# A change to a kernel

A Trainium2 kernel in raw Bass. Each change is traced through the code before it is run; then its result is given, and at the end why.

## The inputs

From the reference program:

~~~python
D_MODEL = 1024
BATCH = 1
SEQ = 256
DEPTH = 1
DEC_BATCH = 8
DEC_SEQ = 4
PAST_LEN = 2048
PAGE_SIZE = 128
D_PLE = 256
EPS = 1e-6
CONV_W = 4
W_LRU = D_MODEL
LRU_BLOCKS = 8
LRU_BW = W_LRU // LRU_BLOCKS
LRU_C = 8.0
D_INNER = 2 * D_MODEL
SSD_HEADDIM = 64
SSD_HEADS = D_INNER // SSD_HEADDIM
SSD_GROUPS = 8
SSD_HPG = SSD_HEADS // SSD_GROUPS
SSD_STATE = 128
SSD_GN = SSD_GROUPS * SSD_STATE
SSD_CONV_DIM = D_INNER + 2 * SSD_GN
SSD_CHUNK = 128
IN_COLS = 2 * W_LRU + D_INNER + SSD_CONV_DIM + SSD_HEADS + 2 * D_MODEL
N_EGROUPS = 4
EXP_PER_GROUP = 4
N_EXPERTS = N_EGROUPS * EXP_PER_GROUP
TOP_K = 2
D_FF_E = 512
kernel_name = 'hybrid_rglru_ssd_hmoe_step'
~~~

The reference program's inputs, by name, type and shape:

~~~text
x_prompt: float32 [1, 256, 1024]
x_sample: float32 [8, 4, 1024]
state_lru_h: float32 [1, 8, 1024]
state_lru_conv: float32 [1, 8, 3, 1024]
state_ssd: float32 [1, 8, 32, 64, 128]
state_ssd_conv: float32 [1, 8, 3, 4096]
p_prompt: float32 [1, 1, 256, 256]
p_sample: float32 [1, 8, 4, 256]
g_mix: float32 [1, 1024]
w_in: float32 [1, 1024, 10272]
lru_conv_w: float32 [1, 4, 1024]
lru_conv_b: float32 [1, 1024]
lru_wa: float32 [1, 8, 128, 128]
lru_ba: float32 [1, 1024]
lru_wx: float32 [1, 8, 128, 128]
lru_bx: float32 [1, 1024]
lru_lambda: float32 [1, 1024]
ssd_conv_w: float32 [1, 4, 4096]
ssd_conv_b: float32 [1, 4096]
ssd_dt_bias: float32 [1, 32]
ssd_A_log: float32 [1, 32]
ssd_D: float32 [1, 32]
ssd_norm_g: float32 [1, 2048]
w_br_lru: float32 [1, 1024, 1024]
w_br_ssd: float32 [1, 2048, 1024]
w_out: float32 [1, 1024, 1024]
g_ffn: float32 [1, 1024]
w_router_g: float32 [1, 1024, 4]
b_router_g: float32 [1, 4]
w_router_e: float32 [1, 1024, 16]
b_router_e: float32 [1, 16]
w1: float32 [1, 16, 1024, 512]
w3: float32 [1, 16, 1024, 512]
w2: float32 [1, 16, 512, 1024]
w_ple_proj: float32 [1, 256, 1024]
g_ple: float32 [1, 1024]
g_ple_gate: float32 [1, 1024]
w_ple_gate: float32 [1, 1024, 1024]
g_final: float32 [1024]
~~~

## The kernel

This version passes the check below. Parts that the changes do not touch are left out, as marked.

~~~python
from contextlib import ExitStack
import numpy as np
import concourse.bass as bass
from concourse import mybir
F32 = mybir.dt.float32
F32R = mybir.dt.float32r
I32 = mybir.dt.int32
ALU = mybir.AluOpType
ACT = mybir.ActivationFunctionType
AX = mybir.AxisListType
ds = bass.ds
P = 128
D = 1024
KC = D // P
NP = 256
NB, NT = 8, 4
NS = NB * NT
T = NP + NS
QC = 2
TOK = [(0, P), (P, P), (NP, NS)]
G = 8
H = 32
PAD = 3 + NP + NB * (3 + NT)
SMP = 3 + NP
CVW = PAD - 3
EPS = 1e-6
NE, NEG, EPG, FF = 16, 4, 4, 512
FC = FF // P
S = 64
XSTEPS = (2 * T - 1) // S
CPE = -(-T // S)
TB = 96
TK = [(0, TB), (TB, TB), (2 * TB, TB)]
BT = 4
SB = BT * S
LS = 2 * BT
NPR = 6
RING = 2 * NPR
O_LRU, O_LGATE, O_Z, O_XS = 0, 1024, 2048, 4096
O_B, O_C, O_DT, O_GA, O_GB = 6144, 7168, 8192, 8224, 9248
IN_COLS = 10272
C_SW, C_SB, C_LW, C_NG, C_GMIX, C_GFFN, C_GPLE, C_GPG, C_GFIN, C_LB, C_BA, C_BX, C_LAM, C_END = (
    0, 128, 160, 192, 208, 216, 224, 232, 240, 248, 256, 264, 272, 280)
K_ID, K_TRI, K_NEG, K_TRIS, K_NEGS, K_BM, K_TIE, K_ONE = 0, 128, 256, 384, 416, 448, 456, 460
K_IOTA = 588
K_ER, K_DR, K_LT, K_ROW = (K_IOTA + SB + 16 * i for i in range(4))
K_THR = K_ROW + 1
K_END = K_THR + CPE - 1
# ... lines 49 to 67 left out
class Signal:
    def __init__(self, sem, per=0, credit=0):
        self.sem, self.per, self.credit = sem, per, credit
    def at(self, g, k):
        return g * self.per + (k + self.credit)
class Chain:
    def __init__(self, eng, sem):
        self.eng, self.sem, self.base, self.k, self.g, self.per = eng, sem, 0, 0, 0, 0
    def enter(self, g, per):
        self.base += self.k
        self.g, self.per, self.k = g, per, 0
    def enter_second(self, g, per):
        self.enter(g, per)
        self.base -= per
    def peel(self, g):
        self.g, self.k = g, 0
    def leave(self, steps):
        assert self.k <= self.per, (self.k, self.per)
        self.base += (steps - 1) * self.per + self.k
        self.g, self.per, self.k = 0, 0, 0
    def __call__(self, ins):
        self.k += 1
        ins.then_inc(self.sem, 1)
        self.eng.wait_ge(self.sem, self.g * self.per + (self.base + self.k))
    def tell(self, ins, sig, k):
        ins.then_inc(sig.sem, 1)
        self.eng.wait_ge(sig.sem, sig.at(self.g, k))
    def step(self, ins, steps, name):
        ins.then_inc(steps.sem, 1)
        self.eng.wait_ge(steps.sem, steps.at(name))
class Steps:
    def __init__(self, sem, names):
        self.sem, self.names = sem, list(names)
    def at(self, name):
        return self.names.index(name) + 1
def build(nc, a):
    with ExitStack() as ctx:
        def sb(name, shape):
            return ctx.enter_context(nc.sbuf_tensor(name, shape, F32))
        def sem(name):
            return ctx.enter_context(nc.semaphore(name))
        def sig(name, per=0, credit=0):
            return Signal(sem(name), per, credit)
        bank = [ctx.enter_context(nc.psum_tensor(f"bank{i}", [P, 512], F32)) for i in range(8)]
        bP, bT, bCB, bCU, bY, bYO = bank[0:2], bank[2], bank[3], bank[4], bank[5:7], bank[7]
        NSLOT = 12
        mixer, moe = ExitStack(), ExitStack()
        def sbm(name, shape):
            return mixer.enter_context(nc.sbuf_tensor(name, shape, F32))
        def sbe(name, shape, dt=F32):
            return moe.enter_context(nc.sbuf_tensor(name, shape, dt))
        wb = sb("wb", [P, 6, KC, P])
        wr = sb("wr", [P, KC, 20])
        cst = sb("cst", [P, K_END])
        par = sb("par", [P, C_END])
        xT = sb("xT", [P, KC, T])
        over_hT = ExitStack()
        hT = over_hT.enter_context(nc.sbuf_tensor("hT", [P, KC, T], F32))
        over_hT.close()
        hTR = ctx.enter_context(nc.sbuf_tensor("hTR", [P, KC, T], F32R))
# ... lines 128 to 138 left out
        TT = sb("TT", [P, T])
# ... lines 140 to 142 left out
        steps = ctx.enter_context(nc.sbuf_tensor("steps", [1, NE + XSTEPS + 1], I32))
        whi = [mixer.enter_context(nc.sbuf_tensor(f"whi{i}", [P, D], F32R)) for i in range(2)]
        wlo = [mixer.enter_context(nc.sbuf_tensor(f"wlo{i}", [P, D], F32R)) for i in range(2)]
        over_arena = ExitStack()
        arena = over_arena.enter_context(nc.sbuf_tensor("arena", [P, 7616], F32))
        over_arena.close()
        arenaR = mixer.enter_context(nc.sbuf_tensor("arenaR", [P, 7616], F32R))
# ... lines 150 to 152 left out
        h_hi = mixer.enter_context(nc.sbuf_tensor("h_hi", [P, KC, T], F32R))
        h_lo = mixer.enter_context(nc.sbuf_tensor("h_lo", [P, KC, T], F32R))
# ... lines 155 to 158 left out
        TM = sbm("TM", [P, 3, 3, H])
        cumT = sbm("cumT", [H, T])
        pads = [sbm(f"pad{i}", [P, PAD]) for i in range(5)]
        cv = [sbm(f"cv{i}", [P, PAD]) for i in range(2)]
        xbc = [sbm(f"xbc{i}", [P, T + 2 * NS * (i < 3)]) for i in range(4)]
# ... lines 164 to 169 left out
        sprev = sbm("sprev", [P, 256])
# ... lines 171 to 173 left out
        br_lo = smalls.enter_context(nc.sbuf_tensor("br_lo", [P, 24, T], F32R))
# ... lines 175 to 183 left out
        AB = sbe("AB", [P, 2, 3])
# ... lines 185 to 191 left out
        br_hi = halves.enter_context(nc.sbuf_tensor("br_hi", [P, 24, T], F32R))
# ... lines 193 to 207 left out
        def wblk(s_):
            return wb[:, s_] if s_ < 6 else wb2[:, (s_ - 4) % 6]
        def wflat(s_):
            return wblk(s_).rearrange("p a b -> p (a b)")
        def wpair(m):
            if m < 3:
                return wb[:, 2 * m:2 * m + 2].rearrange("p u a b -> p (u a b)")
            if m < NPR:
                at = (2 * m - 4) % 6
                return wb2[:, at:at + 2].rearrange("p u a b -> p (u a b)")
            return (wb3a[:, m - NPR] if m < 8 else wb3[:, m - 8]).rearrange("p u a b -> p (u a b)")
        Sin = arena[:, 0:2048].rearrange("p (j b n) -> p j b n", j=2, b=NB)
        Snew = arena[:, 2048:4096].rearrange("p (j b n) -> p j b n", j=2, b=NB)
        sT = arena[:, 4096:5120].rearrange("p (b n) -> p b n", b=NB)
        Bm = arenaR[0:3 * NS, 5120:6144].rearrange("p (b n) -> p b n", b=NB)
        Dg = arenaR[0:2 * H, 6144:7296].rearrange("p (h t) -> p h t", h=4)
# ... lines 224 to 253 left out
        XB = [0, 1, 2, 4, 5, 6, 7, 0]
        EB = [0, 1, 2, 4, 5, 6]
        R4 = [bT, bCB, bCU, bYO]
        bX, bG, bGT, bE = bank[0], bank[2], bank[3], bank[4]
        BACK = [bank[1], bank[5], bank[6], bank[7]]
        BR = UP = [(bP[0], bP[1]), (bY[0], bY[1])]
        BR_LO = [0, 4, 5, 1, 2, 3]
        def rv(o, n, pat=None, **kw):
            w = rt[:, o:o + n]
            return w.rearrange(pat, **kw) if pat else w
# ... lines 264 to 281 left out
        sin_landed, state_out = sem("sin_landed"), sem("state_out")
        pe_pro = Steps(sem("pe_pro"), [f"x{k}" for k in range(KC)] + ["par", "hist", "rms", "dt", "atok", "cum", "tm"])
        act_pro = Steps(sem("act_pro"), [f"sq{k}" for k in range(KC)] + ["rs", "A"] + [f"hh{k}" for k in range(KC)] + ["z", "ln", "dte"])
        dve_pro = Steps(sem("dve_pro"), [f"x{k}" for k in range(KC)] + ["par", "hist"] + [f"hT{k}" for k in range(KC)]
                        + ["hl", "ax", "u", "soft", "aT", "atok", "cum", "dteT", "tm"])
        dve_ch, act_ch, pool_ch = sem("dve_ch"), sem("act_ch"), sem("pool_ch")
        w_large, w_small = sig("w_large", 10), sig("w_small", 10)
        projected = sig("projected", 10, 2)
        proj_free = sig("proj_free", 10, 2)
        pad_hist = sig("pad_hist", 5)
        conv_done = sig("conv_done", 5, 5)
        stashed = sig("stashed", 5, 5)
        silu_done = sig("silu_done", 4, 4)
        y_done = sig("y_done", 1, 1)
        T_ready, T_free = sig("T_ready", 9), sig("T_free", 9, 1)
        CU_ready, CU_free = sig("CU_ready", 6, 3), sig("CU_free", 6, 1)
        CB_ready, CB_free = sig("CB_ready", 2), sig("CB_free", 1, 1)
        Y_ready, Y_free = sig("Y_ready", 3), sig("Y_free", 3, 1)
        YO_ready, YO_free = sig("YO_ready", 1, 1), sig("YO_free", 1, 1)
        diff_ready = sig("diff_ready", 2)
        dg_ready = sig("dg_ready", 1)
        SN = [(bCU, CU_ready, CU_free, 5), (bT, T_ready, T_free, 9), (bCU, CU_ready, CU_free, 6), (bY[0], Y_ready, Y_free, 3)]
# ... lines 304 to 308 left out
        stack_hi, stack_lo = sig("stack_hi", 2), sig("stack_lo", 2)
        sdec_ready = sig("sdec_ready", 2)
        lru_act = sig("lru_act", 1)
        m2_ready = sig("m2_ready", 1)
# ... lines 313 to 342 left out
        LAST = [bank[i] for i in (0, 5, 6, 7, 2, 3, 1, 4)]
        GB = [bank[0], bank[5]]
        OUT = [bank[i] for i in (7, 2, 3, 1, 4, 6)]
# ... lines 346 to 370 left out
        BLOCKS = [(O_XS, 256), (O_XS + 128, 256), (O_B, 128), (O_C, 128), (O_LRU, 128),
                  (O_Z, 256), (O_Z + 128, 256), (O_LGATE, 128), (O_GA, 128), (O_GB, 128)]
        def branch_blocks(eng, split):
            with eng.Fori(0, 3) as i:
                for s in range(6):
                    split(i, s, (s + 2) % 6)
            for s in range(4):
                split(3, s, s + 2)
        block = ctx.enter_context(nc.Block())
        @block.sync
        def _(sp_):
# ... lines 382 to 402 left out
            def load(s, dst, src):
                if nload[s] > 0:
                    sp_.wait_ge(used[s], nload[s])
                eng.dma_start(dst, src).then_inc(landed[s], 16)
                nload[s] += 1
# ... lines 408 to 424 left out
            with sp_.Fori(1, G) as g:
# ... lines 426 to 439 left out
                for j in range(2):
                    eng.dma_start(st_out[ds((g - 1) * 256 + j * P, P)], Snew[:, j]).then_inc(state_out, 16)
            def branch(j, o, free):
                for s, src in ((o, w_lru[:, :, ds(j * P, P)]), (o + 1, w_ssd[:, 0:8, ds(j * P, P)]),
                               (o + 2, w_ssd[:, 8:16, ds(j * P, P)])):
                    free(s)
                    eng.dma_start(wblk(s), src).then_inc(landed[s], 16)
            def last_step(s):
                if s < 5:
                    sp_.wait_ge(w_small.sem, w_small.at(G, s - 4))
# ... lines 450 to 453 left out
            for j in range(2):
                eng.dma_start(st_out[7 * 256 + j * P:7 * 256 + (j + 1) * P], Snew[:, j]).then_inc(state_out, 16)
            sp_.wait_ge(lru_tail.sem, lru_tail.at(G - 1, 2))
            sp_.wait_ge(state_out, 16 * 3 * G + 1)
# ... lines 458 to 461 left out
                def split_before(s):
                    sp_.wait_ge(b_small.sem, b_small.at(i, s + 1 - 6))
# ... lines 464 to 475 left out
            def expert_pair(i, e):
                if i < 4:
                    w, h = (w1, w3)[i % 2], i // 2
                    return w[e, :, 4 * h:4 * h + 4, :]
                return w2[e, :, 2 * (i - 4):2 * (i - 4) + 2, :]
            def pair_load(m, src):
                n = src.shape[1]
                eng.dma_start(wpair(m).rearrange("p (k f) -> p k f", k=n), src).then_inc(w_land[m], 16)
# ... lines 484 to 494 left out
            def pair_free(q, j, i):
                sp_.wait_ge(w_free.sem, w_free.at(q, 4 * j + (i // 2 + 1 if i < 4 else i - 1)))
# ... lines 497 to 527 left out
        def _(pool):
# ... lines 529 to 533 left out
            with pool.Fori(0, G) as g:
                ch.enter(g, 5)
                for i, (src, at) in enumerate(((cstS, 2 * g), (cstS, 2 * g + 1), (cstS, g + 16), (cstS, g + 24), (cstL, g))):
                    pool.wait_ge(conv_done.sem, g * 5 + (i + 1))
                    pool.wait_ge(stashed.sem, g * 5 + (i + 1))
                    v = pads[i][:, SMP:PAD].rearrange("p (b r) -> p b r", r=7)[:, :, 0:3]
# ... lines 540 to 543 left out
                for i, (dst, at) in enumerate(((stS, 2 * g), (stS, 2 * g + 1), (stS, g + 16), (stS, g + 24), (stL, g))):
                    pool.wait_ge(proj_free.sem, proj_free.at(g, i + 1))
                    ch(eng.tensor_copy(dst[:, 0:3, ds(at, 1)].rearrange("p r o -> p (r o)"), pads[i][:, NP:NP + 3]))
                    v = pads[i][:, SMP:PAD].rearrange("p (b r) -> p b r", r=7)[:, :, 4:7]
# ... lines 548 to 567 left out
                for j in range(2):
# ... lines 569 to 571 left out
                    dec = ex[:, j, P + NT - 1:P + NS:NT]
                    ch.tell(eng.tensor_tensor(Snew[:, j], Sin[:, j], dec.unsqueeze(2).to_broadcast([P, NB, P]), ALU.mult), sdec_ready, j + 1)
            ch.leave(G)
            pool.wait_ge(br_small.sem, br_small.at(0, 6))
# ... lines 576 to 585 left out
        def _(act):
# ... lines 587 to 597 left out
            act.wait_ge(pe_pro.sem, pe_pro.at("rms"))
            ch(act_f(rsP[:], bCB[:, 0:T], ACT.Ln, bias=EPS, scale=1.0 / D))
            ch.step(act_f(rsP[:], rsP[:], ACT.Exp, scale=-0.5), act_pro, "rs")
            act.wait_ge(d_small, 48)
            ch.step(act_f(Acol, hc[:, 1:2], ACT.Exp), act_pro, "A")
# ... lines 603 to 605 left out
            def large(g, b):
                act.wait_ge(landed[b % 10 % 5], g * 32 + 16 * (1 + b // 5))
                act_f(whi[b % 2][:], wflat(b % 10 % 5), ACT.Copy).then_inc(w_large.sem, 1)
            large(0, 0)
            large(0, 1)
            act.sem_inc(proj_free.sem, 2)
            act.wait_ge(dve_pro.sem, dve_pro.at("ax"))
            ch.step(act_f(sp[2], sp[1], ACT.Exp, scale=-1.0), act_pro, "z")
            act.wait_ge(dve_pro.sem, dve_pro.at("u"))
            ch.step(act_f(sp[4], sp[3], ACT.Ln), act_pro, "ln")
            act.wait_ge(dve_pro.sem, dve_pro.at("dteT"))
            ch.step(act_f(dteT, dteT, ACT.Exp), act_pro, "dte")
            act.sem_inc(silu_done.sem, 4)
            act.sem_inc(T_free.sem, 1)
            act.sem_inc(CB_free.sem, 1)
            def samples(v):
                return v.rearrange("p (b t) -> p b t", t=NT)
            def new_tokens(v, r0):
                return v[:, SMP:PAD].rearrange("p (b r) -> p b r", r=7)[:, :, r0:r0 + NT]
            def evac(g, i):
                act.wait_ge(projected.sem, projected.at(g, i + 1))
                large(g, i + 2)
                n = i % 10
                act.wait_ge(conv_done.sem, conv_done.at(g, i + 1 - 5 if i < 10 else n + 1))
                act.wait_ge(stashed.sem, stashed.at(g, i + 1 - 5 if i < 10 else n + 1))
                ch(act_f(pads[n][:, 3:SMP], bP[n % 2][:, 0:NP], ACT.Copy))
                ch.tell(act_f(new_tokens(pads[n], 3), samples(bP[n % 2][:, NP:T]), ACT.Copy), proj_free, i + 1)
            def root(g):
                act_f(rsg, rsg, ACT.Sqrt, bias=EPS, scale=1.0 / 256).then_inc(rs_ready.sem, 1)
            def group(g, first, last):
                def silu(i):
                    act.wait_ge(conv_done.sem, conv_done.at(g, i + 1))
                    ch(act_f(xbc[i][:, 0:NP], cv[i % 2][:, 0:NP], ACT.Silu))
                    if i < 3:
                        ch.tell(act_f(xbc[i][:, NP:NP + 3 * NS].rearrange("p (r b t) -> p r b t", r=3, t=NT),
                                      new_tokens(cv[i % 2], 0).unsqueeze(1).to_broadcast([P, 3, NB, NT]), ACT.Silu), silu_done, i + 1)
                    else:
                        ch.tell(act_f(samples(xbc[i][:, NP:T]), new_tokens(cv[i % 2], 0), ACT.Silu), silu_done, i + 1)
                def decay(c):
                    act.wait_ge(masked.sem, masked.at(g, c + 1))
                    t = tw[:, c, :] if c < 2 else tws[:]
                    ch.tell(act_f(t, t, ACT.Exp), decay_ready, c + 1)
                def raw(i, dst):
                    act.wait_ge(projected.sem, projected.at(g, i + 1))
                    large(g, i + 2)
                    ch.tell(act_f(dst, bP[i % 2][:, 0:T], ACT.Copy), proj_free, i + 1)
                def from_T(k, dst, n):
                    act.wait_ge(T_ready.sem, T_ready.at(g, k))
                    ch.tell(act_f(dst, bT[:, 0:n], ACT.Copy), T_free, k)
# ... lines 655 to 663 left out
                for j in range(2):
                    act.wait_ge(projected.sem, projected.at(g, 6 + j))
                    large(g, 7 + j)
                    if j == 0:
                        act.wait_ge(lru_tail.sem, lru_tail.at(g, 0))
                    ch.tell(act_f(zs[:, j, :], bP[(5 + j) % 2][:, 0:T], ACT.Silu), proj_free, 6 + j)
                act.wait_ge(Y_ready.sem, Y_ready.at(g, 1))
                ch(act_f(rr[:], bY[0][:, 0:T], ACT.Sigmoid, bias=par[:, ds(g + C_BA, 1)]))
                ch.tell(act_f(ii[:], bY[1][:, 0:T], ACT.Sigmoid, bias=par[:, ds(g + C_BX, 1)]), Y_free, 1)
                ch(act_f(TT[:], rr[:], ACT.Tanh, scale=kc2[:, 1, ds(g, 1)]))
                ch.tell(act_f(aS[:], rr[:], ACT.Exp, scale=kc2[:, 0, ds(g, 1)]), lru_act, 1)
                def decay_rows(c):
                    n = TOK[c][1]
                    act.wait_ge(diff_ready.sem, diff_ready.at(g, c))
                    for h in range(2):
                        p = slice(64 * h, 64 * h + 64)
                        ins = act_f(ex[p, :, P * (c - 1):P * (c - 1) + n],
                                    bCU[p, 0:4 * n].rearrange("p (j h q) -> p j h q", j=2, h=2)[:, :, h, :], ACT.Exp)
                    ch.tell(ins, CU_free, c + 1)
                decay(0)
                decay_rows(1)
                raw(7, gl[:])
                decay(1)
                raw(8, ga[:, ds(g, 1), :].rearrange("p o t -> p (o t)"))
                from_T(4, sprev[:], 256)
                decay_rows(2)
                decay(2)
                act.wait_ge(xdte_ready.sem, xdte_ready.at(g, 3))
                act_f(bS, btok[0:3 * NS, 2, :], ACT.Copy).then_inc(stack_hi.sem, 1)
                act_f(xS, xdte[0:3 * NS, 2, :], ACT.Copy).then_inc(stack_hi.sem, 1)
                act.wait_ge(m2_ready.sem, m2_ready.at(g, 1))
                ch.tell(act_f(TT[:], TT[:], ACT.Sqrt), m_ready, 1)
                if not first:
                    root(g)
                from_T(5, sT[:, 0:4, :].rearrange("p b n -> p (b n)"), 512)
                from_T(6, sT[:, 4:8, :].rearrange("p b n -> p (b n)"), 512)
                raw(9, gb[:, ds(g, 1), :].rearrange("p o t -> p (o t)"))
                from_T(7, sT[:, 0:4, :].rearrange("p b n -> p (b n)"), 512)
                from_T(8, sT[:, 4:8, :].rearrange("p b n -> p (b n)"), 512)
                if not last:
                    evac(g, 10)
                ch.tell(act_f(gl[:], gl[:], ACT.Gelu_apprx_tanh), gelu_ready, 1)
                ch(act_f(cv[1][:, 0:1], cv[1][:, 1:2], ACT.Silu))
                act.wait_ge(y_done.sem, y_done.at(g, 1))
                ch.tell(act_f(tw[:, :, 0:T], yb[:, ds(2 * g, 2), :], ACT.Square), sq_ready, 1)
                if not last:
                    evac(g, 11)
                act.wait_ge(CB_ready.sem, CB_ready.at(g, 2))
                ch.tell(act_f(rsg, bCB[:, 0:T], ACT.Copy), CB_free, 1)
            evac(0, 0)
            evac(0, 1)
            ch.enter(0, 12)
            group(0, True, False)
            with act.Fori(1, G - 1) as g:
                ch.enter_second(g, 12)
                group(g, False, False)
            ch.peel(G - 1)
# ... lines 721 to 730 left out
            def branch_large(i, s, slot):
                act.wait_ge(landed[slot], i * 16 + 16 * (2 * G * (slot < 5) + (s + 2) // 6 + 1))
                act.wait_ge(b_done.sem, b_done.at(i, s + 1))
                act_f(whi[s % 2][:], wflat(slot), ACT.Copy).then_inc(b_large.sem, 1)
            branch_blocks(act, branch_large)
            act.wait_ge(gates_ready, 2)
            def square_x2(j):
                act.wait_ge(dve_mid.sem, dve_mid.at(f"x2_{j}"))
                ch.step(act_f(sq[:, j, :], xT[:, j, :], ACT.Square, scale=1.0 / 32), act_mid, f"sqf{j}")
            square_x2(0)
            square_x2(1)
# ... lines 742 to 757 left out
            act.wait_ge(pe_mid.sem, pe_mid.at("route"))
            ch.step(act_f(rsF[0:TB], bY[0][0:TB, 60:63], ACT.Sqrt, bias=EPS), act_mid, "rsq")
            act.wait_ge(dve_mid.sem, dve_mid.at("rsF"))
            def hi(i):
                c, hf = i // 2, i % 2
                act.wait_ge(pe_mid.sem, pe_mid.at(f"ht{i}"))
                ch.step(act_f(htok[:, c, 512 * hf:512 * hf + 512], R4[i % 4][0:TB, :], ACT.Identity, scale=rsF[0:TB, c:c + 1]), act_mid, f"hi{i}")
            for i in range(4):
                hi(i)
# ... lines 767 to 774 left out
            def x_out(u, n, b, dst):
                act.wait_ge(gathered.sem, n)
                act_f(dst[:, 2 * u:2 * u + 2, :].rearrange("p k s -> p (k s)"), b[:, :], ACT.Copy).then_inc(x_ready.sem, 1)
            for i in range(BT):
                x_out(i, i + 1, X0[i], xq[0])
            act.wait_ge(pe_mid.sem, pe_mid.at("erms"))
            ch(act_f(rs2, bank[6][:, 0:T], ACT.Ln, bias=EPS, scale=1.0 / D))
            ch.step(act_f(rs2, rs2, ACT.Exp, scale=-0.5), act_mid, "ers")
            act.wait_ge(pe_mid.sem, pe_mid.at("wrow"))
# ... lines 784 to 805 left out
            def square_x4(j):
                act.wait_ge(dve_end.sem, dve_end.at(f"x4_{j}"))
                ch.step(act_f(sq[:, j, :], xT[:, j, :], ACT.Square, scale=1.0 / 32), act_end, f"sy{j}")
# ... lines 809 to 822 left out
        def _(dve):
            v = nc.vector
            ch = Chain(dve, dve_ch)
            for k in range(KC):
                dve.wait_ge(pe_pro.sem, pe_pro.at(f"x{k}"))
                v.tensor_copy(xT[:, k, :], bank[XB[k]][:, 0:T]).then_inc(dve_pro.sem, 1)
            dve.wait_ge(pe_pro.sem, pe_pro.at("par"))
            ch.step(v.tensor_copy(par[:], bank[4][:, 0:C_END]), dve_pro, "par")
            for i in range(5):
# ... lines 832 to 839 left out
            def norm(dst, src, col, r, steps, name):
                for k in range(KC):
                    v.scalar_tensor_tensor(out=dst[:, k, :], in0=src[:, k, :], scalar=par[:, col + k:col + k + 1],
                                           in1=r, op0=ALU.mult, op1=ALU.mult).then_inc(steps.sem, 1)
                assert steps.at(f"{name}{KC - 1}") == steps.at(f"{name}0") + KC - 1
            dve.wait_ge(act_pro.sem, act_pro.at("rs"))
            norm(ya, xT, C_GMIX, rsP[:], dve_pro, "hT")
# ... lines 847 to 850 left out
            def small(g, b):
                s = b % 10 % 5
                dve.wait_ge(w_large.sem, w_large.at(g, b + 1))
                v.tensor_tensor(wlo[b % 2][:], wflat(s), whi[b % 2][:].bitcast(F32), ALU.subtract).then_inc(w_small.sem, 1)
# ... lines 855 to 858 left out
            ch(v.tensor_scalar(sp[0][0:H, 0:T], bank[4][0:H, 0:T], hc[:, 0:1], None, ALU.add))
            ch(v.tensor_scalar(sp[0][:, T:T + 8], par[:, C_LAM:C_LAM + 8], -1.0, None, ALU.mult))
            ch.step(v.scalar_tensor_tensor(out=sp[1], in0=sp[0], scalar=-1.0, in1=sp[0], op0=ALU.mult, op1=ALU.max), dve_pro, "ax")
            dve.wait_ge(act_pro.sem, act_pro.at("z"))
# ... lines 863 to 895 left out
            ch.step(v.tensor_copy(TM[0:3 * NS, :, 2, :], tmb[0:3 * NS, :, 2, :]), dve_pro, "tm")
            dve.sem_inc(conv_done.sem, 5)
            dve.sem_inc(y_done.sem, 1)
            dve.sem_inc(CU_free.sem, 1)
            dve.sem_inc(Y_free.sem, 1)
            dve.sem_inc(YO_free.sem, 1)
            dve.sem_inc(lru_tail.sem, 1)
            def new_tokens(w):
                return w[:, SMP:PAD].rearrange("p (b r) -> p b r", r=7)[:, :, 0:NT]
            def samples(w):
                return w.rearrange("p (b t) -> p b t", t=NT)
            def conv(g, i, wcol, stride, bcol, at, n=0):
                dve.wait_ge(proj_free.sem, proj_free.at(g, i + 1 + 10 * n))
                dve.wait_ge(pad_hist.sem, pad_hist.at(g, i + 1 + 5 * n))
                dve.wait_ge(silu_done.sem, silu_done.at(g, i - 1 + 4 * n))
                x, y = pads[i], cv[i % 2]
                w = lambda k: par[:, ds(at + (wcol + k * stride), 1)]
                ch(v.tensor_scalar(y[:, 0:CVW], x[:, 0:CVW], w(0), par[:, ds(at + bcol, 1)], ALU.mult, ALU.add))
                for k in (1, 2):
                    ch(v.scalar_tensor_tensor(out=y[:, 0:CVW], in0=x[:, k:k + CVW], scalar=w(k), in1=y[:, 0:CVW],
                                              op0=ALU.mult, op1=ALU.add))
                if i < 4:
                    ch.tell(v.scalar_tensor_tensor(out=y[:, 0:CVW], in0=x[:, 3:3 + CVW], scalar=w(3), in1=y[:, 0:CVW],
                                                   op0=ALU.mult, op1=ALU.add), conv_done, i + 1 + 5 * n)
                else:
                    ch(v.scalar_tensor_tensor(out=u[:, 0:NP], in0=x[:, 3:3 + NP], scalar=w(3), in1=y[:, 0:NP],
                                              op0=ALU.mult, op1=ALU.add))
                    xs_ = x[:, SMP:PAD].rearrange("p (b r) -> p b r", r=7)[:, :, 3:7]
                    ch.tell(v.scalar_tensor_tensor(out=samples(u[:, NP:T]), in0=xs_, scalar=w(3), in1=new_tokens(y),
                                                   op0=ALU.mult, op1=ALU.add), conv_done, i + 1 + 5 * n)
            small(0, 2)
            conv(0, 0, C_SW, 32, C_SB, 0)
            small(0, 3)
            def norm_rows(g):
                dve.wait_ge(rs_ready.sem, rs_ready.at(g, 0))
                ch(v.reciprocal(rsg, rsg))
                for j in range(2):
                    t = yb[:, ds(2 * g + (j - 2), 1), :].rearrange("p o t -> p (o t)")
                    ch(v.scalar_tensor_tensor(out=t, in0=t, scalar=par[:, ds(2 * g + (C_NG + j - 2), 1)], in1=rsg,
                                              op0=ALU.mult, op1=ALU.mult))
            def group(g, first, last):
                def tokens(c):
                    n = TOK[c][1] if c < 2 else 3 * NS
                    dve.wait_ge(T_ready.sem, T_ready.at(g, c + 1))
                    ch(v.tensor_tensor(xdt[0:n, c, :].rearrange("p (h e) -> p h e", h=4), bT[0:n, 0:256].rearrange("p (h e) -> p h e", h=4),
                                       TM[0:n, 0, c, ds(g * 4, 4)].unsqueeze(2).to_broadcast([n, 4, 64]), ALU.mult))
                    ch.tell(v.tensor_copy(btok[0:n, c, :], bT[0:n, 256:384]), T_free, c + 1)
                def diff(c):
                    n = TOK[c][1]
                    t = tw[:, c, :] if c < 2 else tws[:]
                    dve.wait_ge(CU_ready.sem, CU_ready.at(g, c + 1))
                    ins = v.tensor_tensor(t.rearrange("p (h q) -> p h q", h=4), bCU[0:n, 0:4 * n].rearrange("p (h q) -> p h q", h=4),
                                          TM[0:n, 1, c, ds(g * 4, 4)].unsqueeze(2).to_broadcast([n, 4, n]), ALU.subtract)
                    ch.tell(ins, CU_free, 1) if c == 0 else ch.tell(ins, diff_ready, c)
                def weights(c):
                    t0, n = TOK[c]
                    t = tw[:, c, :] if c < 2 else tws[:]
                    dve.wait_ge(decay_ready.sem, decay_ready.at(g, c + 1))
                    dve.wait_ge(CB_ready.sem, CB_ready.at(g, 1))
                    t4 = t.rearrange("p (h q) -> p h q", h=4)
                    ch.tell(v.tensor_tensor(t4, t4, bCB[0:n, t0:t0 + n].unsqueeze(1).to_broadcast([n, 4, n]), ALU.mult), W_ready, c + 1)
                conv(g, 1, C_SW, 32, C_SB, 2 * g + 1)
                small(g, 4)
                conv(g, 2, C_SW, 32, C_SB, g + 16)
                small(g, 5)
                conv(g, 3, C_SW, 32, C_SB, g + 24)
                small(g, 6)
                conv(g, 4, C_LW, 8, C_LB, g)
                small(g, 7)
                tokens(0)
# ... lines 966 to 990 left out
                    ch(ins) if j == 0 else ch.tell(ins, Y_free, 2)
                dve.wait_ge(CU_ready.sem, CU_ready.at(g, 4))
                dve.wait_ge(state_out, g * 48 + 1)
                for j in range(2):
                    ch(v.tensor_scalar(fin[:, j, :], bCU[:, 256 * j:256 * j + P],
                                       ex[:, j, P - 1:P], None, ALU.mult))
                    ins = v.tensor_tensor(fin[:, j, :], fin[:, j, :], bCU[:, 256 * j + P:256 * j + 2 * P], ALU.add)
                    ch(ins) if j == 0 else ch.tell(ins, CU_free, 4)
                small(g, 11)
                def new_states(k):
                    j, hf = k // 2, k % 2
                    b, ready, free, n = SN[k]
                    dve.wait_ge(ready.sem, ready.at(g, n))
                    dve.wait_ge(sdec_ready.sem, sdec_ready.at(g, j + 1))
                    t = Snew[:, j, 4 * hf:4 * hf + 4, :].rearrange("p b n -> p (b n)")
                    ch.tell(v.tensor_tensor(t, t, b[:, :], ALU.add), free, n)
                new_states(0)
                dve.wait_ge(m_ready.sem, m_ready.at(g, 1))
                ch(v.memset(TT[:, 0:1], 1.0))
                ch(v.tensor_tensor(ii[:], ii[:], u[:], ALU.mult))
                ch(v.tensor_tensor(ii[:], ii[:], TT[:], ALU.mult))
                h0 = h0T[:, :, ds(g, 1)].rearrange("p b o -> p (b o)")
                ch(v.tensor_tensor(rr[:, 0:NB], aS[:, NP:T:NT], h0, ALU.mult))
                ch(v.tensor_tensor(ii[:, NP:T:NT], ii[:, NP:T:NT], rr[:, 0:NB], ALU.add))
                ch(v.memset(aS[:, 0:1], 0.0))
                ch(v.memset(aS[:, NP:T:NT], 0.0))
                ch(v.tensor_tensor_scan(rr[:], aS[:], ii[:], 0.0, ALU.mult, ALU.add))
                dve.wait_ge(YO_ready.sem, YO_ready.at(g, 1))
                ch.tell(v.tensor_tensor(yot, bYO[:, 0:320].rearrange("p (j t) -> p j t", j=2), ex[:], ALU.mult), YO_free, 1)
                ch(v.tensor_tensor(yb[:, ds(2 * g, 2), P:T], yb[:, ds(2 * g, 2), P:T], yot, ALU.add))
                dve.wait_ge(proj_free.sem, proj_free.at(g, 7))
                ch.tell(v.tensor_tensor(yb[:, ds(2 * g, 2), :], yb[:, ds(2 * g, 2), :], zs[:], ALU.mult), y_done, 1)
                if not last:
                    small(g, 12)
                new_states(1)
                new_states(2)
                new_states(3)
                ch(v.tensor_copy(hfin[:, 0:1, ds(g, 1)].rearrange("p b o -> p (b o)"), rr[:, NP - 1:NP]))
                ch(v.tensor_copy(hfin[:, 1:9, ds(g, 1)].rearrange("p b o -> p (b o)"), rr[:, NP + NT - 1:T:NT]))
                if not last:
                    conv(g, 0, C_SW, 32, C_SB, 2 * g + 2, n=1)
                    small(g, 13)
                dve.wait_ge(gelu_ready.sem, gelu_ready.at(g, 1))
                ch.tell(v.tensor_tensor(ya[:, ds(g, 1), :].rearrange("p o t -> p (o t)"), rr[:], gl[:], ALU.mult), lru_tail, 1)
            ch.enter(0, 38)
            group(0, True, False)
            with dve.Fori(1, G - 1) as g:
                ch.enter_second(g, 38)
                group(g, False, False)
            ch.peel(G - 1)
            group(G - 1, False, True)
            norm_rows(G)
            dve.sem_inc(lru_tail.sem, 1)
            ch.leave(G)
            dve.sem_inc(b_small.sem, 6 + 2)
            dve.sem_inc(br_done.sem, 2)
            for t in range(6):
# ... lines 1048 to 1053 left out
                def branch_small(s):
                    dve.wait_ge(b_large.sem, b_large.at(i, s + 3))
                    slot = (s + 2) % 6
                    v.tensor_tensor(wlo[s % 2][:], wflat(slot), whi[s % 2][:].bitcast(F32), ALU.subtract).then_inc(b_small.sem, 1)
# ... lines 1058 to 1066 left out
            def merge(i, jj):
                dve.wait_ge(gates_ready, 2)
                dve.wait_ge(b_done.sem, b_done.at(i, 3 * jj + 3))
                ch(v.tensor_tensor(u[:], BR[jj][0][:, 0:T], ga[:, ds(2 * i + jj, 1), :].rearrange("p o t -> p (o t)"), ALU.mult))
                ch(v.tensor_tensor(ii[:], BR[jj][1][:, 0:T], gb[:, ds(2 * i + jj, 1), :].rearrange("p o t -> p (o t)"), ALU.mult))
                ch.tell(v.tensor_tensor(mg[:, ds(2 * i + jj, 1), :].rearrange("p o t -> p (o t)"), u[:], ii[:], ALU.add), br_done, jj + 1)
            with dve.Fori(0, 3) as i:
                ch.enter(i, 4)
                branch_step(i, 6)
            ch.peel(3)
            branch_step(3, 4)
            ch.leave(4)
            def sum_x2(j):
                dve.wait_ge(act_mid.sem, act_mid.at(f"sqf{j}"))
                ins = v.tensor_copy(accf, sq[:, 0, :]) if j == 0 else v.tensor_tensor(accf, accf, sq[:, j, :], ALU.add)
                ch.step(ins, dve_mid, f"acc{j}")
            for j in range(8):
                dve.wait_ge(used[6 + j % 4], 1 + j // 4)
                ch.step(v.tensor_tensor(xT[:, j, :], xT[:, j, :], R4[j % 4][:, 0:T], ALU.add), dve_mid, f"x2_{j}")
                ch.step(v.tensor_scalar(xg[:, j, :], xT[:, j, :], par[:, C_GFFN + j:C_GFFN + j + 1], None, ALU.mult), dve_mid, f"xf{j}")
                if j > 0:
                    sum_x2(j - 1)
# ... lines 1089 to 1129 left out
            def match_slots(last):
                for c in range(3):
                    ch(v.tensor_scalar(eA[:, c, :], iota, AB[0:TB, 0, c:c + 1], None, ALU.is_equal))
                for c in range(3):
                    ch(v.scalar_tensor_tensor(out=pick[:, c, :], in0=iota, scalar=AB[0:TB, 1, c:c + 1], in1=eA[:, c, :],
                                              op0=ALU.is_equal, op1=ALU.add))
                last(v.tensor_scalar(AB[0:TB], AB[0:TB], -float(SB), None, ALU.add))
# ... lines 1137 to 1186 left out
            for p in range(4):
# ... lines 1188 to 1191 left out
                for h in range(2):
                    j = p + 4 * h
                    v.tensor_scalar(hT[:, j, :], xT[:, j, :], par[:, C_GPG + j:C_GPG + j + 1], None, ALU.mult).then_inc(dve_end.sem, 1)
            dve.wait_ge(act_end.sem, act_end.at("grs"))
            def gate_in(j):
                dve.wait_ge(gate_done, j + 1)
                if j >= 2:
                    dve.wait_ge(act_end.sem, act_end.at(f"sig{j - 2}"))
                ch.step(v.tensor_tensor(gt[j % 2], GB[j % 2][:, 0:T], rs, ALU.mult), dve_end, f"t{j}")
            def gate_out(j):
                dve.wait_ge(act_end.sem, act_end.at(f"sig{j}"))
                ch(v.tensor_tensor(sgu, sg[j % 2], eT[:, j, :], ALU.mult))
                ch.step(v.tensor_tensor(xT[:, j, :], xT[:, j, :], sgu, ALU.add), dve_end, f"x4_{j}")
                ch.step(v.tensor_scalar(xg[:, j, :], xT[:, j, :], par[:, C_GFIN + j:C_GFIN + j + 1], None, ALU.mult), dve_end, f"xg{j}")
            def gate_sum(j):
                dve.wait_ge(act_end.sem, act_end.at(f"sy{j}"))
                ins = v.tensor_copy(accy, sq[:, 0, :]) if j == 0 else v.tensor_tensor(accy, accy, sq[:, j, :], ALU.add)
                ch.step(ins, dve_end, f"acc{j}")
# ... lines 1210 to 1222 left out
        def _(pe):
# ... lines 1224 to 1245 left out
            def rms(b, src, steps, names, order=range(KC)):
                for n, k in enumerate(order):
                    if names:
                        pe.wait_ge(names[0].sem, names[0].at(f"{names[1]}{k}"))
                    ins = mm(b[:, 0:T], ones, src[:, k, :], start=(n == 0), stop=(n == KC - 1))
                ins.then_inc(steps.sem, 1)
# ... lines 1252 to 1257 left out
            def proj(g, i):
                pe.wait_ge(w_small.sem, w_small.at(g, i + 1))
                pe.wait_ge(proj_free.sem, proj_free.at(g, i - 1))
                for k in range(KC):
                    hi, lo = (t[i % 2][:, k * P:(k + 1) * P] for t in (whi, wlo))
                    mm(bP[i % 2][:, 0:T], hi, h_hi[:, k, :], start=(k == 0), stop=False)
                    mm(bP[i % 2][:, 0:T], hi, h_lo[:, k, :], start=False, stop=False)
                    ins = mm(bP[i % 2][:, 0:T], lo, h_hi[:, k, :], start=False, stop=(k == KC - 1))
                ins.then_inc(projected.sem, 1)
# ... lines 1267 to 1292 left out
            def group(g, last):
                def token_major(c):
                    t0, n = TOK[c]
                    pe.wait_ge(T_free.sem, T_free.at(g, c))
                    for i in range(3):
                        if c < 2:
                            ins = tr(bT[0:n, i * P:(i + 1) * P], xbc[i][:, t0:t0 + n], ident)
                        else:
                            ins = tr(bT[0:3 * NS, i * P:(i + 1) * P], xbc[i][:, t0:t0 + 3 * NS], ident)
                    ins.then_inc(T_ready.sem, 1)
                def cum_rows(c):
                    t0, n = TOK[c]
                    pe.wait_ge(CU_free.sem, CU_free.at(g, c))
                    mm(bCU[:, 0:4 * n].rearrange("p (h q) -> p h q", h=4), oneR, Dg[:, :, t0:t0 + n],
                       start=True, stop=True).then_inc(CU_ready.sem, 1)
                def y_diag(c):
                    t0, n = TOK[c]
                    pe.wait_ge(W_ready.sem, W_ready.at(g, c + 1))
                    w = (tw[:, c, :] if c < 2 else tws[:]).rearrange("p (h q) -> p h q", h=4)
                    for j in range(2):
                        for h in range(2):
                            ins = mm(bY[j][64 * h:64 * h + 64, t0:t0 + n], xdt[0:n, c, (2 * j + h) * 64:(2 * j + h + 1) * 64],
                                     w[:, 2 * j + h, :], start=True, stop=True)
                    return ins
                def state_T(j, hf):
                    k = 5 + 2 * j + hf
                    if j == 0 and hf == 0:
                        pe.wait_ge(sin_landed, g * 32 + 32)
                    pe.wait_ge(T_free.sem, T_free.at(g, k - 1))
                    for b in range(4):
                        ins = tr(bT[:, b * P:(b + 1) * P], Sin[:, j, 4 * hf + b, :], ident)
                    ins.then_inc(T_ready.sem, 1)
                def y_state(j):
                    pe.wait_ge(T_free.sem, T_free.at(g, 6 + 2 * j))
                    for b in range(NB):
                        ins = mm(bYO[:, j * 160 + P + NT * b:j * 160 + P + NT * b + NT], sT[:, b, :],
                                 xbc[3][:, NP + NT * b:NP + NT * b + NT], start=True, stop=True)
                    return ins
                def new_states(k):
                    j, hf = k // 2, k % 2
                    b, ready, free, n = SN[k]
                    pe.wait_ge(free.sem, free.at(g, n - 1))
                    mm(b[:, :], xS[:, j * P:(j + 1) * P], Bm[:, 4 * hf:4 * hf + 4, :].rearrange("p b n -> p (b n)"),
                       start=True, stop=True).then_inc(ready.sem, 1)
                for i in range(2, 6):
                    proj(g, i)
                pe.wait_ge(silu_done.sem, silu_done.at(g, 4))
                pe.wait_ge(CB_free.sem, CB_free.at(g, 0))
                for c, (t0, n) in enumerate(TOK):
# ... lines 1342 to 1347 left out
                pe.wait_ge(gate_landed, g * 32 + 32)
                pe.wait_ge(conv_done.sem, conv_done.at(g, 5))
                pe.wait_ge(Y_free.sem, Y_free.at(g, 0))
                mm(bY[0][:, 0:T], wg[:, 0, :], u[:], start=True, stop=True)
# ... lines 1352 to 1423 left out
            def route(j):
                pe.wait_ge(dve_mid.sem, dve_mid.at(f"xf{j}"))
                for c, (t0, n) in enumerate(TK):
                    mm(bY[0][0:n, 20 * c:20 * c + 20], xg[:, j, t0:t0 + n], wr[:, j, :], start=False, stop=False)
# ... lines 1428 to 1463 left out
            def tokens_T(i):
                c, hf = i // 2, i % 2
                t0, n = TK[c]
                for k in range(4):
                    ins = tr(R4[i % 4][0:n, k * P:(k + 1) * P], xg[:, 4 * hf + k, t0:t0 + n], ident)
                ins.then_inc(pe_mid.sem, 1)
# ... lines 1470 to 1490 left out
            def gather(k, b):
                for c in range(3):
                    ins = mm(b[:, SB * (k % 2):SB * (k % 2) + SB], htok[:, c, k * P:(k + 1) * P], pick[:, c, :],
                             start=(c == 0), stop=(c == 2))
                return ins
            def put_back(p, banks):
                for h in range(2):
                    r = slice(S * h, S * h + S)
                    ins = mm(banks[h][:, 0:T], y_sb[r, p * P:(p + 1) * P], back_now[r, :], start=True, stop=True)
                ins.then_inc(cmb_ready.sem, 1)
# ... lines 1501 to 1571 left out
            def gate(j):
                if j % 2 == 0:
                    pe.wait_ge(w_land[j // 2], n_loops * (8 * LS) + 16)
                if j >= 2:
                    pe.wait_ge(dve_end.sem, dve_end.at(f"t{j - 2}"))
                w = wpair(j // 2).rearrange("p (k c) -> p k c", k=KC)[:, :, (j % 2) * P:(j % 2 + 1) * P]
                for n, k in enumerate(X3):
                    if j == 0:
                        pe.wait_ge(dve_end.sem, dve_end.at(f"hg{k}"))
                    ins = mm(GB[j % 2][:, 0:T], w[:, k, :], hT[:, k, :], start=(n == 0), stop=(n == KC - 1))
                ins.then_inc(gate_done, 1)
            def rows_out(j):
                pe.wait_ge(dve_end.sem, dve_end.at(f"xg{j}"))
                for c, (t0, n) in enumerate(TOK):
                    tr(OUT[2 * c + j // 4][0:n, (j % 4) * P:(j % 4 + 1) * P], xg[:, j, t0:t0 + n], ident)
# ... lines 1587 to 1596 left out
_INS = ["x_prompt", "x_sample", "state_lru_h", "state_lru_conv", "state_ssd", "state_ssd_conv", "p_prompt", "p_sample",
# ... lines 1598 to 1601 left out
_OUTS = [("y_prompt", (1, NP, D)), ("y_sample", (NB, NT, D)), ("new_lru_h_p", (1, 1, D)), ("new_lru_conv_p", (1, 1, 3, D)),
         ("new_ssd_p", (1, 1, H, 64, P)), ("new_ssd_conv_p", (1, 1, 3, 4096)), ("new_lru_h_s", (1, NB, D)),
         ("new_lru_conv_s", (1, NB, 3, D)), ("new_ssd_s", (1, NB, H, 64, P)), ("new_ssd_conv_s", (1, NB, 3, 4096))]
def kernel(**inputs):
# ... lines 1606 to 1611 left out
    for name in _INS + ["constants"]:
        x = constants() if name == "constants" else _np.ascontiguousarray(inputs[name])
        arrays[f"in_{name}"] = x
        aps[name] = nc.dram_tensor(f"in_{name}", x.shape, _mybir.dt.from_np(x.dtype), kind="ExternalInput").ap()
    for name, shape in _OUTS:
        aps[name] = nc.dram_tensor(f"out_{name}", shape, _mybir.dt.float32, kind="ExternalOutput").ap()
# ... lines 1618 to 1621 left out
~~~

## The check

Each version is built for the chip and then run in the instruction-level simulator with its race detector on. The run must end, and the outputs must be finite and agree with the reference within bounds. A version can fail by a data race, a semaphore race, a deadlock, NaN or inf, wrong values, a read of memory that it has not written, or a refusal by the build. The simulator fills memory that was never written with NaN and refuses most reads of bytes that still belong to an earlier tile.

## Change 1, to the kernel above

~~~diff
--- before.py
+++ after.py
@@ -289,6 +289,7 @@
         projected = sig("projected", 10, 2)
         proj_free = sig("proj_free", 10, 2)
         pad_hist = sig("pad_hist", 5)
+        tap_ready = sig("tap_ready", 5)
         conv_done = sig("conv_done", 5, 5)
         stashed = sig("stashed", 5, 5)
         silu_done = sig("silu_done", 4, 4)
@@ -630,6 +631,14 @@
                 act.wait_ge(stashed.sem, stashed.at(g, i + 1 - 5 if i < 10 else n + 1))
                 ch(act_f(pads[n][:, 3:SMP], bP[n % 2][:, 0:NP], ACT.Copy))
                 ch.tell(act_f(new_tokens(pads[n], 3), samples(bP[n % 2][:, NP:T]), ACT.Copy), proj_free, i + 1)
+                r = i // 10
+                act.wait_ge(pad_hist.sem, pad_hist.at(g, n + 1 + 5 * r))
+                if n == 0:
+                    act.wait_ge(conv_done.sem, conv_done.at(g, 5 * r))
+                at, wcol, bcol = ((2 * g + 2 * r + n, C_SW, C_SB), (2 * g + 2 * r + n, C_SW, C_SB), (g + r + 16, C_SW, C_SB),
+                                  (g + r + 24, C_SW, C_SB), (g + r, C_LW, C_LB))[n]
+                act_f(cv[n % 2][:, 0:CVW], pads[n][:, 0:CVW], ACT.Identity, scale=par[:, ds(at + wcol, 1)],
+                      bias=par[:, ds(at + bcol, 1)]).then_inc(tap_ready.sem, 1)
             def root(g):
                 act_f(rsg, rsg, ACT.Sqrt, bias=EPS, scale=1.0 / 256).then_inc(rs_ready.sem, 1)
             def group(g, first, last):
@@ -685,7 +694,6 @@
                 raw(7, gl[:])
                 decay(1)
                 raw(8, ga[:, ds(g, 1), :].rearrange("p o t -> p (o t)"))
-                from_T(4, sprev[:], 256)
                 decay_rows(2)
                 decay(2)
                 act.wait_ge(xdte_ready.sem, xdte_ready.at(g, 3))
@@ -695,13 +703,14 @@
                 ch.tell(act_f(TT[:], TT[:], ACT.Sqrt), m_ready, 1)
                 if not first:
                     root(g)
+                from_T(4, sprev[:], 256)
                 from_T(5, sT[:, 0:4, :].rearrange("p b n -> p (b n)"), 512)
                 from_T(6, sT[:, 4:8, :].rearrange("p b n -> p (b n)"), 512)
                 raw(9, gb[:, ds(g, 1), :].rearrange("p o t -> p (o t)"))
                 from_T(7, sT[:, 0:4, :].rearrange("p b n -> p (b n)"), 512)
-                from_T(8, sT[:, 4:8, :].rearrange("p b n -> p (b n)"), 512)
                 if not last:
                     evac(g, 10)
+                from_T(8, sT[:, 4:8, :].rearrange("p b n -> p (b n)"), 512)
                 ch.tell(act_f(gl[:], gl[:], ACT.Gelu_apprx_tanh), gelu_ready, 1)
                 ch(act_f(cv[1][:, 0:1], cv[1][:, 1:2], ACT.Silu))
                 act.wait_ge(y_done.sem, y_done.at(g, 1))
@@ -905,12 +914,9 @@
             def samples(w):
                 return w.rearrange("p (b t) -> p b t", t=NT)
             def conv(g, i, wcol, stride, bcol, at, n=0):
-                dve.wait_ge(proj_free.sem, proj_free.at(g, i + 1 + 10 * n))
-                dve.wait_ge(pad_hist.sem, pad_hist.at(g, i + 1 + 5 * n))
-                dve.wait_ge(silu_done.sem, silu_done.at(g, i - 1 + 4 * n))
+                dve.wait_ge(tap_ready.sem, tap_ready.at(g, i + 1 + 5 * n))
                 x, y = pads[i], cv[i % 2]
                 w = lambda k: par[:, ds(at + (wcol + k * stride), 1)]
-                ch(v.tensor_scalar(y[:, 0:CVW], x[:, 0:CVW], w(0), par[:, ds(at + bcol, 1)], ALU.mult, ALU.add))
                 for k in (1, 2):
                     ch(v.scalar_tensor_tensor(out=y[:, 0:CVW], in0=x[:, k:k + CVW], scalar=w(k), in1=y[:, 0:CVW],
                                               op0=ALU.mult, op1=ALU.add))
@@ -997,14 +1003,6 @@
                     ins = v.tensor_tensor(fin[:, j, :], fin[:, j, :], bCU[:, 256 * j + P:256 * j + 2 * P], ALU.add)
                     ch(ins) if j == 0 else ch.tell(ins, CU_free, 4)
                 small(g, 11)
-                def new_states(k):
-                    j, hf = k // 2, k % 2
-                    b, ready, free, n = SN[k]
-                    dve.wait_ge(ready.sem, ready.at(g, n))
-                    dve.wait_ge(sdec_ready.sem, sdec_ready.at(g, j + 1))
-                    t = Snew[:, j, 4 * hf:4 * hf + 4, :].rearrange("p b n -> p (b n)")
-                    ch.tell(v.tensor_tensor(t, t, b[:, :], ALU.add), free, n)
-                new_states(0)
                 dve.wait_ge(m_ready.sem, m_ready.at(g, 1))
                 ch(v.memset(TT[:, 0:1], 1.0))
                 ch(v.tensor_tensor(ii[:], ii[:], u[:], ALU.mult))
@@ -1015,6 +1013,14 @@
                 ch(v.memset(aS[:, 0:1], 0.0))
                 ch(v.memset(aS[:, NP:T:NT], 0.0))
                 ch(v.tensor_tensor_scan(rr[:], aS[:], ii[:], 0.0, ALU.mult, ALU.add))
+                def new_states(k):
+                    j, hf = k // 2, k % 2
+                    b, ready, free, n = SN[k]
+                    dve.wait_ge(ready.sem, ready.at(g, n))
+                    dve.wait_ge(sdec_ready.sem, sdec_ready.at(g, j + 1))
+                    t = Snew[:, j, 4 * hf:4 * hf + 4, :].rearrange("p b n -> p (b n)")
+                    ch.tell(v.tensor_tensor(t, t, b[:, :], ALU.add), free, n)
+                new_states(0)
                 dve.wait_ge(YO_ready.sem, YO_ready.at(g, 1))
                 ch.tell(v.tensor_tensor(yot, bYO[:, 0:320].rearrange("p (j t) -> p j t", j=2), ex[:], ALU.mult), YO_free, 1)
                 ch(v.tensor_tensor(yb[:, ds(2 * g, 2), P:T], yb[:, ds(2 * g, 2), P:T], yot, ALU.add))
~~~

### Trace

1. Hunks in order.
 - New signal `tap_ready`, per 5, credit 0.
 - `evac` gains waits on `pad_hist` and, for n == 0, on `conv_done`, plus an unchained ScalarE Identity that reads `pads[n]` and `par` and writes `cv[n % 2][:, 0:CVW]`.
 - `from_T(4, ...)` moves after `root(g)`; it touches `bT`, `sprev`, `T_free`.
 - `from_T(8, ...)` moves after `evac(g, 10)`.
 - DVE `conv` loses three waits and its first `ch(v.tensor_scalar(...))`, and gains one wait on `tap_ready`.
 - `new_states` and `new_states(0)` move from before the `m_ready` wait to after the scan. `ch.enter(0, 38)` and `ch.enter_second(g, 38)` are untouched.

2. Counts of `tap_ready`. Increments come from evac(0,0) and evac(0,1), giving 2. In group 0, evacs 2, 3, 4 give 5, provided the left-out ACT lines call them. Evacs 10 and 11 then give 7. `conv(0,0)` waits for 1. `conv(g,1)` at g=1 waits for 5+2 = 7. `conv(g,0,n=1)` waits for 5g+6, which evac(g,10) supplies. A middle trip, g=4, has `conv(g,1)` waiting for 22: four groups at 5 plus the leading 2. In the last group `not last` suppresses evacs 10 and 11 and the matching conv, so these numbers line up.

3. Is the new operation legal, and are its inputs written? It is SBUF to SBUF with `[P, 1]` scale and bias. The Trainium skill's ScalarE page gives func(scale*in + bias) with such operands, so the arithmetic matches the removed multiply and add. Columns: for n=0, r=1, `at` is 2g+2, as in `conv(g, 0, C_SW, 32, C_SB, 2 * g + 2, n=1)`. For n=1, r=1, 2g+2+1 equals 2(g+1)+1. For n=2, 3, 4 with r=0 the values are g+16, g+24 and g, matching the conv calls. `par` is finished at the DVE step "par", and ACT waits for the later "ax" before any evac. The pad body is covered by the preceding `ch` and `ch.tell`, and the history by `pad_hist.at(g, n + 1 + 5 * r)`.

4. Can the tap overwrite a `cv` still in use? For evac(g,10), `cv[0]` was last used by conv 4, and `conv_done.at(g, 5)` = 5g+10 covers it with the credit of 5. For evac(g,11), silu(3) was completed by its own `ch.tell`, and the one-column dummy Silu on `cv[1]` is chained before it. For evacs 2 to 4, silu(i-2) must come first; those ACT lines are left out, so this order stays open. Reuse of `pads[n]` is ordered: the next evac or history copy waits for `conv_done`, whose conv waited for the tap's increment.

5. Could ACT's added `pad_hist` wait close a cycle? evac(g,10) now needs Pool's iteration g+1, first history copy. Pool's visible wait for it is `conv_done` at 5(g+1)+1, met by conv(g,0). The rest of Pool's iteration g is partly left out, so it cannot be settled further. `from_T(8)` after evac(g,10) is a cycle only if PE waits for T_free 8 before proj 10; that PE order is also left out. The same holds for `from_T(4)` against the PE users of `sprev`.

6. Does moving `new_states(0)` leave DVE's data ordered? It still waits for CU_ready 5 and `sdec_ready`, and still tells CU_free 5. The scan block touches `TT`, `ii`, `u`, `h0T`, `rr` and `aS`, none of them `Snew` or bank `bCU`. In-group order among `new_states(0)`, (1), (2), (3) is kept. What it delays is PE's use of CU_free 5, while the scan block's only added wait, `m_ready`, depends on ACT's `m2_ready` step. Nothing printed makes that step need CU_free 5.

7. Now the removed chained instruction. Does `Chain` tolerate fewer calls per group? `__call__` increments `dve_ch` by one and waits for `g * per + (base + k)`. In a hardware loop each trip must therefore add exactly `per`. A smaller real count makes the target run ahead; `leave` asserts only `k <= per`, so the build does not catch a shortfall.

8. Count for a middle group before the change, from printed lines.
 - `conv` 1, 2, 3: 3 chained calls each, 9.
 - `conv` 4: 4.
 - `tokens`: one per call, taken as three calls, 3.
 - `ch(ins) if j == 0` before Y_free 2: 1.
 - `fin`: 3.
 - Scan block: memset, mult, mult, mult, add, memset, memset, scan, 8.
 - `yb` add: 1.
 - `hfin`: 2.
 - `conv(g, 0, n=1)`: 3.
 - `norm_rows`: 3, taken as called once in each group that is not first.
 That is 37, and the remaining left-out lines account for one more to reach 38. The passing version could not have had fewer than 38, since its waits would then be unreachable, as step 7 shows.

9. Was 38 possibly slack on the other side, with a real count of 43? Then each wait in later trips would have been met before its own instruction completed, by 5 increments per trip. Dependent in-place updates such as the `y` chain in `conv` would be unordered. The Trainium skill's VectorE page says the drain does not make a same-engine read-after-write safe, so the passing version is unlikely to have had such a count. Hence 38 was likely exact.

10. After the change each conv makes one chained call fewer. A middle trip has conv 1 to 4 and conv 0 with n=1, so 5 fewer: 33. `tell` does not count in `k`, and the new tap increments `tap_ready`, not `dve_ch`.

11. Run it. Let B be the count before group 0 and k0 the traced calls of group 0. `enter_second(1, 38)` sets base = B + k0 - 38.
 - g=1: first target 38 + B + k0 - 38 + 1 = B+k0+1. The semaphore stands at B+k0, and the instruction makes it B+k0+1. Met. The trip ends at B+k0+33.
 - g=2: the first chained call waits for 76 + B + k0 - 38 + 1 = B+k0+39. Its own increment gives B+k0+34. Five are missing, and only DVE increments `dve_ch`.
 DVE stops there for ever. A middle trip such as g=4 would be short by 15, but is never reached. The peeled last group is not reached either.

12. Weighing. The stall at g=2 is certain on every schedule. The order questions of steps 4 and 5 rest on unseen lines. If silu and evac were ordered badly there, a race on `cv` could appear earlier, but the added `conv_done` wait for n == 0 alone suggests the silus do precede the taps. The forecast is that DVE hangs in its second loop trip on `dve_ch`, and ACT, PE, Pool and sync then stall behind it.

Verdict before the run: it deadlocks (chance of passing: 3 in 100).

### Result

The version deadlocked.

~~~text
DeadlockException: Deadlock detected!
simulate(): machine quiescent with 6 timeline(s) still parked — deadlock:
  Core 0: DVE waits for an instruction of its own.
  The program has branches, so an instruction said to be still to come may never run.
  Core 0: DVE is stuck at I-6557 (FusedRegOps, just before kernel.py:921): dve_ch (Sem139) is 95 and must be >= 100. DVE I-2609 (TensorScalarPtr, kernel.py:921) adds 1 on each pass of its loop, and DVE is stuck in that loop at I-6557; 164 more instructions would add to it.
  Core 0: ACT is stuck at I-1389 (Activation, kernel.py:647): conv_done (Sem148) is 16 and must be >= 17. DVE I-2633 (TensorScalarPtr, kernel.py:924) adds 1 on each pass of its loop, and DVE is stuck in that loop at I-6557; 8 more instructions would add to it.
  Core 0: SP is stuck at I-6465 (FusedRegOps, just before kernel.py:436): w_small (Sem143) is 24 and must be >= 25. DVE I-2648 (TensorTensor, kernel.py:863) adds 1 on each pass of its loop, and DVE is stuck in that loop at I-6557; 17 more instructions would add to it.
  Core 0: PE is stuck at I-4410 (EventSemaphore, just before kernel.py:1269): w_small (Sem143) is 24 and must be >= 25. DVE I-2648 (TensorTensor, kernel.py:863) adds 1 on each pass of its loop, and DVE is stuck in that loop at I-6557; 17 more instructions would add to it.
  Core 0: PL is stuck at I-947 (RegisterAlu, just before kernel.py:547): proj_free (Sem145) is 25 and must be >= 26. ACT I-1370 (Activation, kernel.py:633) adds 1 on each pass of its loop, and ACT is stuck in that loop at I-1389; 17 more instructions would add to it.
~~~

## Trying a fix

Steps 10 and 11 found it: DVE's `dve_ch` stands at 95 against 100, the five calls missing per trip. The stride must be 33. The peeled group with `norm_rows(G)` likely makes 34 calls, so `ch.leave(G)` must precede `norm_rows(G)` to keep its assert true.

~~~diff
--- before.py
+++ after.py
@@ -1039,14 +1039,14 @@
                 dve.wait_ge(gelu_ready.sem, gelu_ready.at(g, 1))
                 ch.tell(v.tensor_tensor(ya[:, ds(g, 1), :].rearrange("p o t -> p (o t)"), rr[:], gl[:], ALU.mult), lru_tail, 1)
-            ch.enter(0, 38)
+            ch.enter(0, 33)
             group(0, True, False)
             with dve.Fori(1, G - 1) as g:
-                ch.enter_second(g, 38)
+                ch.enter_second(g, 33)
                 group(g, False, False)
             ch.peel(G - 1)
             group(G - 1, False, True)
+            ch.leave(G)
             norm_rows(G)
             dve.sem_inc(lru_tail.sem, 1)
-            ch.leave(G)
             dve.sem_inc(b_small.sem, 6 + 2)
             dve.sem_inc(br_done.sem, 2)
~~~

Each middle trip then adds 33 and its targets advance by 33. `leave` folds in 7 * 33 plus the peeled calls, likely 31, and resets the count, so the three calls of `norm_rows(G)` continue exactly. The risk is a left-out branch on `last` or a late race around the taps; two groups already ran through the new order, so a pass is likely. Chance of passing: 87 in 100.

The patched version passed the check.

The pass confirms the stride of 33 for every trip, and the peeled group and `norm_rows(G)` ran to the end; a chip run was not made. The patch cures the fault, adds no order and gives up nothing of the change. The count of 34 is a guess at left-out lines, as "likely" says, so "must precede" is not proven: no run tested the move of `ch.leave(G)` alone.

## Why change 1 failed

The rule comes from the code's `Chain`: a wait target is `self.g * self.per + (self.base + self.k)`, so each loop trip must make exactly `per` chained calls. Before the change a middle trip made 38 calls, equal to the `per` of `enter_second`: fewer leave a target out of reach, and more let a wait pass before its own instruction completes. The change left 33 calls while the targets still advanced by 38, so in the trip g=2 `dve_ch` stood at 95 against 100. The increments and waits are the program's own, so a chip would hang as well (not run).

The trace in hindsight. The forecast was right. Step 11 decided it, with its targets for the first chained call of g=2; steps 7 and 10 supply its rule and the drop of five. Step 5 is incomplete: before that history copy the code also prints `pool.wait_ge(stashed.sem, g * 5 + (i + 1))`, which the step does not weigh. Step 8 lists 37 calls and rests the 38th call, two of the three `tokens` calls and the place of `norm_rows` on left-out lines. The message closes that gap: short by five against a `per` of 38 in the trip g=2 means that the trip g=1 made 33 calls, and the five that the diff removed bring the earlier count to 38. What the steps do not reach is the peeled group, where `norm_rows(G)` counts against the assert in `leave`. Step 12's guess about silu order was unseen. The patched version keeps the taps and the moves of `from_T` and `new_states(0)` (steps 5 and 6) and passes through all groups, which settles them for the simulator.

To carry over. When a change removes or adds a chained call inside a hardware loop whose wait targets are computed as trip times a fixed `per`, recount the calls of a middle trip against `per`, and recount the peeled last trip against any assert on it.
